# A change to a kernel

A Trainium2 kernel in Tile. Each change is traced through the code before it is run; then its result is given, and at the end why.

## The inputs

From the reference program:

~~~python
D_MODEL = 2048
BATCH = 1
SEQ = 512
DEPTH = 1
HEAD_DIM = 64
N_HEADS_SWA = 16
N_KV_SWA = 4
N_HEADS_FOX = 16
WINDOW = 128
BLOCK = 128
SWA_WIDTH = N_HEADS_SWA * HEAD_DIM
KV_WIDTH = N_KV_SWA * HEAD_DIM
FOX_WIDTH = N_HEADS_FOX * HEAD_DIM
MIX_WIDTH = SWA_WIDTH + FOX_WIDTH
IN_COLS = SWA_WIDTH + 2 * KV_WIDTH + 3 * FOX_WIDTH + N_HEADS_FOX
N_GROUPS = 4
EXPERTS_PER_GROUP = 8
N_EXPERTS = N_GROUPS * EXPERTS_PER_GROUP
TOP_K = 2
D_EXPERT = 512
MOE_BLOCK = 128
EPS = 1e-6
kernel_name = "hymba_swa_sink_fox_hier_moe_adaln"
_drawn_inputs = setup_inputs
def setup_inputs(seed: int = 0) -> dict:
    key = jax.random.key(seed)
    ks = jax.random.split(key, 20)
    f32 = jnp.float32
    L, D = DEPTH, D_MODEL
    def nrm(k, shape, s):
        return s * jax.random.normal(k, shape, f32)
    return {
        "x": nrm(ks[0], (BATCH, SEQ, D), 1.0),
        "c": nrm(ks[1], (BATCH, D), 1.0),
        "w_ada": nrm(ks[2], (L, D, 6 * D), 0.5 * D ** -0.5),
        "b_ada": nrm(ks[3], (L, 6 * D), 0.01),
        "norm_mix_g": 1.0 + nrm(ks[4], (L, D), 0.05),
        "w_in": nrm(ks[5], (L, D, IN_COLS), D ** -0.5),
        "b_forget": 4.0 + nrm(ks[6], (L, N_HEADS_FOX), 0.5),
        "sinks": nrm(ks[7], (L, N_HEADS_SWA), 1.0),
        "out_norm_swa_g": 1.0 + nrm(ks[8], (L, SWA_WIDTH), 0.05),
        "out_norm_fox_g": 1.0 + nrm(ks[9], (L, FOX_WIDTH), 0.05),
        "w_out": nrm(ks[10], (L, MIX_WIDTH, D), MIX_WIDTH ** -0.5),
        "norm_moe_g": 1.0 + nrm(ks[11], (L, D), 0.05),
        "w_group": nrm(ks[12], (L, D, N_GROUPS), D ** -0.5),
        "b_group": nrm(ks[13], (L, N_GROUPS), 0.01),
        "w_expert": nrm(ks[14], (L, D, N_EXPERTS), D ** -0.5),
        "b_expert": nrm(ks[15], (L, N_EXPERTS), 0.01),
        "w_gate": nrm(ks[16], (L, N_EXPERTS, D, D_EXPERT), D ** -0.5),
        "w_up": nrm(ks[17], (L, N_EXPERTS, D, D_EXPERT), D ** -0.5),
        "w_down": nrm(ks[18], (L, N_EXPERTS, D_EXPERT, D), D_EXPERT ** -0.5),
        "final_g": 1.0 + nrm(ks[19], (D,), 0.05),
    }
def setup_inputs(seed=0):
    import zlib
    import numpy as np
    out = dict(_drawn_inputs(seed))
    spreads = {}
    factors = {'b_ada': 3.551,
     'norm_mix_g': 2.959,
     'sinks': 13.091,
     'out_norm_swa_g': 4.308,
     'out_norm_fox_g': 4.455,
     'norm_moe_g': 2.947,
     'b_group': 8.0,
     'b_expert': 8.0}
    for name, (base, spread) in spreads.items():
        noise = np.random.default_rng([zlib.crc32(name.encode()), seed]).standard_normal(out[name].shape)
        drawn = base * np.exp(spread * noise) if base else spread * noise
        out[name] = __import__('jax').numpy.asarray(drawn.astype(out[name].dtype))
    for name, factor in factors.items():
        out[name] = (out[name] * factor).astype(out[name].dtype)
    return out
~~~

## The kernel

This version passes the check below. Parts that the changes do not touch are left out, as marked.

~~~python
from contextlib import ExitStack
from itertools import chain
import concourse.bass as bass
import concourse.tile as tile
from concourse import mybir
from concourse._compat import with_exitstack
F32 = mybir.dt.float32
F32R = mybir.dt.float32r
BF = mybir.dt.bfloat16
I32 = mybir.dt.int32
AF = mybir.ActivationFunctionType
OP = mybir.AluOpType
AX = mybir.AxisListType
T = 512
D = 2048
TB = 4
# ... lines 17 to 48 left out
):
    nc = tc.nc
    PSUM = bass.MemoryType.PSUM
    V, S, G, PE, SP = nc.vector, nc.scalar, nc.gpsimd, nc.tensor, nc.sync
# ... lines 53 to 65 left out
    big = ctx.enter_context(tc.tile_pool(name="big", bufs=1))
# ... lines 67 to 69 left out
    sb = att.enter_context(tc.tile_pool(name="start", bufs=1))
# ... lines 71 to 77 left out
    ident = big.tile([128, 128], F32, name="ident")
    G.memset(ident, 1.0)
    G.affine_select(ident, ident, pattern=[[-1, 128]], compare_op=OP.is_equal, fill=0.0, base=0,
# ... lines 81 to 90 left out
    V.tensor_scalar(csig, csig, 1.0, None, op0=OP.add)
# ... lines 92 to 105 left out
        V.scalar_tensor_tensor(dst, tmp, 1.5, dst, op0=OP.add, op1=OP.mult)
# ... lines 107 to 167 left out
    def mm3(o, lhi, llo, rhi, rlo, first, last, **kw):
        PE.matmul(o, lhi, rhi, start=first, stop=False, **kw)
        PE.matmul(o, lhi, rlo, start=False, stop=False, **kw)
        PE.matmul(o, llo, rhi, start=False, stop=last, **kw)
    hT_hi = fr.tile([128, 4, 4, T], F32R, tag="B", name="hT_hi")
    hT_lo = [big.tile([128, 4 * n, T], F32R, tag=f"C{i}", name=f"hT_lo{i}") for i, n in enumerate((3, 1))]
    def kt(ts, k, sl=slice(0, T)):
        return ts[k // 12][:, k % 12, sl]
    def proj_T(accs, hi, lo, cc, j, jj, o=0):
        for i, a in enumerate(accs):
            sl = slice(o + i * 128, o + (i + 1) * 128)
            mm3(a, hi[:, jj, sl], lo[:, jj, sl], hT_hi[:, cc, j, :], kt(hT_lo, 4 * cc + j),
                cc == 0 and j == 0, cc == 3 and j == 3)
    xt = [big.tile([128, D], F32, tag=f"A{tb}", name=f"xt{tb}") for tb in range(TB)]
    xT = [sb.tile([128, 4, T], F32, name=f"xT{i}") for i in range(4)]
    rsb = fr.tile([128, T], F32, tag="gacc1", name="rsb", bufs=1)
# ... lines 184 to 198 left out
    def columns():
        vt = ps.tile([128, 2, 24], F32, tag="tr", name="vt")
        for j in range(2):
            PE.transpose(vt[:, j, :], vrow[:, 128 * j:128 * j + 128], ident[:24, :24])
        V.tensor_copy(vecs.rearrange("p n (u j) -> p n u j", j=2), vt.rearrange("p j (n u) -> p n u j", n=3))
        gps = ps.tile([128, 16], F32, tag="tr", name="gps")
        PE.transpose(gps, grow, ident[:16, :16])
        V.tensor_copy(gout, gps)
    def begin():
        for tb in range(TB):
            SP.dma_start(xt[tb], x[tb * 128:(tb + 1) * 128, :])
        scr = fr.tile([128, 2, 1024], F32, tag="ga", name="sqscr")
        for tb in range(TB):
# ... lines 212 to 216 left out
            for i in range(4):
                tr = ps.tile([128, 4, 128], F32, tag=f"acc{(4 * tb + i) % 6}", name=f"xTp_{tb}_{i}")
                for j in range(4):
                    k = 4 * i + j
                    PE.transpose(tr[:, j, :], xt[tb][:, k * 128:(k + 1) * 128], ident)
                o = xT[i][:, :, tb * 128:(tb + 1) * 128]
# ... lines 223 to 226 left out
        V.tensor_reduce(ssx, sx2, axis=AX.X, op=OP.add)
        V.tensor_scalar(ssx, ssx, 1.0 / D, EPS, op0=OP.mult, op1=OP.add)
        rsqrt_(rsx, ssx, tsx)
    def norm_row():
        rb = ps.tile([128, T], F32, tag="tr", name="rb")
        for tb in range(TB):
            PE.matmul(rb[:, tb * 128:(tb + 1) * 128], rsx[:, tb:tb + 1].to_broadcast([128, 128]), ident,
# ... lines 234 to 243 left out
    def gemv(u0, u1):
        n = 256 * (u1 - u0)
        ks = slice(2 * u0, 2 * u1)
        per = 512 // n
        for sec, dst in ((0, shA), (1, scA)):
            gv = ps.tile([128, 512], F32, tag="gv", name=f"gv_{sec}_{u0}")[:, :n]
            cols = slice(sec * D + u0 * 256, sec * D + u1 * 256)
# ... lines 251 to 276 left out
    def make_h(u0, u1):
        for k in range(2 * u0, 2 * u1 + 1):
            if k < 2 * u1:
                v = xT[k // 4][:, k % 4, :]
                V.scalar_tensor_tensor(v, v, scA[:, k:k + 1], rsb, op0=OP.mult, op1=OP.mult)
                S.activation(hT_hi[:, k // 4, k % 4, :], v, AF.Identity, bias=shA[:, k:k + 1])
            if k > 2 * u0:
                i, j = divmod(k - 1, 4)
                V.scalar_tensor_tensor(kt(hT_lo, k - 1), xT[i][:, j, :], shA[:, k - 1:k], hT_hi[:, i, j, :].bitcast(F32),
# ... lines 286 to 306 left out
    for what in FILLS:
        for kind, i, *to in what:
            if kind == "q":
                items += cols_items(((512 + 128 * i, 128), (768 + 128 * i, 128)), True)
            elif kind == "h":
# ... lines 312 to 338 left out
        for cc in range(4):
# ... lines 340 to 357 left out
        for _ in prev:
# ... lines 359 to 367 left out
    sb = att.enter_context(tc.tile_pool(name="att", bufs=1, reuse_waits="tile"))
    tri = sb.tile([128, 128], F32, tag="k0", name="tri")
    G.memset(tri, 1.0)
    G.affine_select(tri, tri, pattern=[[1, 128]], compare_op=OP.is_ge, fill=0.0, base=0, channel_multiplier=-1)
    causal_b = sb.tile([128, 128], BF, name="causal_b")
    G.memset(causal_b, 0.0)
    G.affine_select(causal_b, causal_b, pattern=[[-1, 128]], compare_op=OP.is_ge, fill=-BIG, base=0,
                    channel_multiplier=1)
    dist = sb.tile([128, 256], BF, name="dist")
    G.iota(dist, pattern=[[-1, 256]], base=128, channel_multiplier=1, allow_small_or_imprecise_dtypes=True)
    G.affine_select(dist, dist, pattern=[[-1, 256]], compare_op=OP.is_ge, fill=BIG, base=128,
                    channel_multiplier=1)
    G.affine_select(dist, dist, pattern=[[1, 256]], compare_op=OP.is_ge, fill=BIG, base=-1,
                    channel_multiplier=-1)
    ident_b = sb.tile([128, 128], BF, name="ident_b")
    V.tensor_copy(ident_b, ident)
    HALVES = [(e, slice(64 * e, 64 * e + 64), slice(64 - 64 * e, 128 - 64 * e)) for e in range(2)]
# ... lines 385 to 397 left out
    kTa = fr.tile([128, 2, 2, T], F32R, tag="ga", name="kTa")
    kTl = [sb.tile([128, 2, T], F32R, tag=t, name=f"kTl_{t}") for t in ("q1", "l1")]
    qTa = {}
    def q_chunks(g, i):
        qTa[g, i] = big.tile([128, 2, 2, T], F32R, tag=f"A{2 + i}", name=f"qTa_{g}_{i}")
# ... lines 403 to 405 left out
    for _ in prev:
# ... lines 407 to 417 left out
    def bank(shape, name):
        return pb["pool"].tile(shape, F32, tag=pb["tag"], name=name, bufs=pb["bufs"])
    oT = [big.tile([128, 4, T], F32, tag=f"A{i}", name=f"oT{i}") for i in range(2)]
# ... lines 421 to 424 left out
    def transposed(name, evacs):
        banks = accs("acc", name)
        for q in range(8):
# ... lines 428 to 432 left out
            else:
                for i, evac in enumerate(evacs):
                    for j in range(2):
                        sl = slice(i * 128, (i + 1) * 128)
                        mm3(banks[i], hi[:, j, sl], lo[:, j, sl], hT_hi[:, 3, 2 + j, :], kt(hT_lo, 14 + j),
# ... lines 438 to 440 left out
    def natural(w, banks, evac):
        per = 512 // w
        views = []
        def mm(q, hi, lo, tb, j):
            cc, k = q // 2, 2 * (q % 2) + j
            sl = slice(tb * 128, (tb + 1) * 128)
            mm3(views[tb], hT_hi[:, cc, k, sl], kt(hT_lo, 4 * cc + k, sl), hi[:, j], lo[:, j],
# ... lines 448 to 469 left out
    def ada_side(seq, pool, btag, bn):
        def finish(sec, g, acc):
            if sec in (3, 4):
                cp = bank([128, 4], f"cm_{sec}_{g}")
# ... lines 474 to 481 left out
            else:
                sl = slice(g * 512, (g + 1) * 512)
                p = bank([128, 512], f"gr_{sec}_{g}")
# ... lines 485 to 488 left out
                held.append(lambda: S.activation(o[:, sl], p, AF.Copy))
                if not hold[0]:
                    held.pop()()
        for sec, g in seq:
# ... lines 493 to 498 left out
            for n in range(8):
                if n < 7:
                    ts.append(ada_load(sec, g, (n + 1) // 2, 2 * ((n + 1) % 2)))
                for j in range(2):
                    s = csil[:, n // 2, 2 * (n % 2) + j:2 * (n % 2) + j + 1]
                    E, a = ((V, acc), (G, acc1))[j]
                    if n == 0:
                        E.tensor_scalar(a, ts[n][:, j, :], s, None, op0=OP.mult)
                    elif j == 0:
                        V.scalar_tensor_tensor(a, ts[n][:, j, :], s, a, op0=OP.mult, op1=OP.add)
                    else:
                        S.activation(ts[n][:, j, :], ts[n][:, j, :], AF.Copy, scale=s)
                        G.tensor_add(a, a, ts[n][:, j, :])
                    yield
            G.tensor_add(acc, acc, acc1)
            if sec in (2, 5):
                (G if sec == 5 else V).tensor_add(acc[0:1, :], acc[0:1, :], brow)
# ... lines 516 to 522 left out
    cumT = fr.tile([128, T], F32R, tag="gacc1", name="cumT", bufs=1)
    pick = sb.tile([128, 16], F32R, name="pick")
    V.tensor_add(pick, ident[:, 0:16], ident[:, 32:48])
# ... lines 526 to 531 left out
        V.tensor_tensor(az, az, zf, op=OP.max)
        S.activation(az, az, AF.Exp, scale=-1.0)
        S.activation(az, az, AF.Ln, bias=1.0)
        V.tensor_scalar(zf, zf, 0.0, None, op0=OP.min)
        V.tensor_sub(zf, zf, az)
    def cumulate():
        cps = bank([128, TB, 16], "cps")
        for tb in range(TB):
# ... lines 540 to 542 left out
    def cumulated(fill):
# ... lines 544 to 548 left out
        t = bank([128, TB, 128], "cumT")
        for tb in range(TB):
            PE.transpose(t[:, tb, :], cum[:, tb, :], ident)
# ... lines 552 to 554 left out
    def finish_o(o, r, chunk, kind):
        v = oT[chunk // 4][:, chunk % 4, :]
        S.activation(v, o, AF.Copy)
        rb = bank([128, T], f"rb_{chunk}")
        for n in range(TB):
            for e in range(2):
                PE.matmul(rb[64 * e:64 * e + 64, n * 128:(n + 1) * 128], r[:, e, n:n + 1].to_broadcast([128, 64]), ident,
                          start=n == 0, stop=n == TB - 1)
        V.tensor_mul(v, v, rb)
        sq = sb.tile([128, T], F32, tag="P", name=f"sq_{chunk}", bufs=PB)
        last = chunk == 15
        if last:
            S.activation(sq, v, AF.Square)
        else:
            G.tensor_mul(sq, v, v)
        if kind not in ssq:
            ssq[kind] = sb.tile([128, T], F32, tag="ssq", name=f"ssq_{kind}", bufs=1)
            G.tensor_copy(ssq[kind], sq)
        else:
            (V if last else G).tensor_add(ssq[kind], ssq[kind], sq)
    class Unit:
        pass
    def swa_units(pairs):
        for p in pairs:
            o = pb["pool"].tile([128, T], F32, tag="o", name=f"oa_{p}")
            bias = {}
            nm = sb.tile([128, 4, 2, 4], F32, tag="nm", name=f"nma_{p}", bufs=2)
            for half in range(2):
                pts = []
                for e in range(2):
# ... lines 585 to 587 left out
                    def a1(u=u, h=h, half=half, e=e, g=g, hf=hf, bias=bias, nm=nm):
# ... lines 589 to 592 left out
                        s = bank([128, 2, 256], f"sa_{h}_{half}")
                        u.P = sb.tile([128, 2, 256], F32, tag="P", name=f"pa_{h}_{half}", bufs=PB)
                        u.w = [256 if 2 * half + b else 128 for b in range(2)]
                        for b in range(2):
                            n, w = 2 * half + b, u.w[b]
                            k0 = (n - 1) * 128 if n else 0
                            sl = slice(n * 128, (n + 1) * 128)
                            PE.matmul(s[:, b, :w], q[:, sl], k[:, k0:k0 + w], start=True, stop=False)
                            PE.matmul(s[:, b, :w], q[:, sl], kl[:, k0:k0 + w], start=False, stop=True)
# ... lines 602 to 610 left out
                    def a2(last=half and e, nm=nm):
                        if last:
                            V.tensor_add(nm[:, 1], nm[:, 1], nm[:, 2])
                            V.reciprocal(nm[:, 3], nm[:, 1])
                    def b_(u=u, h=h, half=half, pts=pts):
                        pt = sb.tile([128, 4, 128], F32, tag="PT", name=f"pta_{h}_{half}", bufs=PTB)
                        tp = bank([128, 4, 128], f"ta_{h}_{half}")
                        nb = 0
                        for b in range(2):
                            for kb in range(u.w[b] // 128):
                                PE.transpose(tp[:, nb, :], u.P[:, b, kb * 128:(kb + 1) * 128], ident)
# ... lines 622 to 624 left out
                    def c_(p=p, half=half, o=o, pts=pts, nm=nm):
                        plan = (((0, slice(0, 2), 0, 256), (1, slice(2, 3), 128, 128)) if half == 0 else
                                ((2, slice(1, 3), 256, 256), (1, slice(0, 1), 256, 128), (3, slice(3, 4), 384, 128)))
# ... lines 628 to 636 left out
    def fox_units(pairs, qk, vbs):
        for p in pairs:
            o = pb["pool"].tile([128, T], F32, tag="o", name=f"ob_{p}")
            bias = {}
            nm = sb.tile([128, 4, 2, 4], F32, tag="nm", name=f"nmb_{p}", bufs=2)
            for half in range(2):
                pts = {}
                for e in range(2):
                    for b in range(2):
                        u = Unit()
                        h = 2 * p + e
                        def pre(h=h, e=e, bias=bias):
                            bp = bank([128, T], f"bp_{h}")
                            PE.matmul(bp, pick[:, h:h + 1].to_broadcast([128, 128]), cumT, start=True, stop=True)
                            bias[e] = sb.tile([128, T], F32, tag="bias", name=f"bb_{h}", bufs=2)
                            S.activation(bias[e], bp, AF.Copy)
                        def a1(u=u, h=h, e=e, p=p, n=2 * half + b, bias=bias, nm=nm):
                            q, k, kl = qk[p]
                            sl = slice(n * 128, (n + 1) * 128)
                            w = u.w = (n + 1) * 128
                            s = bank([128, T], f"sb_{h}_{n}")
                            PE.matmul(s[:, :w], q[:, e, sl], k[:, e, :w], start=True, stop=False)
                            PE.matmul(s[:, :w], q[:, e, sl], kl[:, e, :w], start=False, stop=False)
# ... lines 660 to 665 left out
                        def a2(last=half and e and b, nm=nm):
                            if last:
                                V.reciprocal(nm[:, 3], nm[:, 1])
                        def b_(u=u, h=h, e=e, half=half, b=b, pts=pts):
# ... lines 670 to 672 left out
                            tp = bank([128, 4, 128], f"tb_{h}_{n}")
                            for kb in range(n + 1):
                                PE.transpose(tp[:, kb, :], u.P[:, kb * 128:(kb + 1) * 128], ident)
# ... lines 676 to 701 left out
        late, at = None, -1
# ... lines 703 to 739 left out
    def heads2(i):
        q, k, kl = qks[i] = [sb.tile(s, F32R, tag=f"{t}{i % 2}", name=f"{t}_{i}")
                             for t, s in (("q", [128, 2, T]), ("k", [128, 2, T]), ("l", [128, 2, T]))]
# ... lines 743 to 758 left out
    def norm_o(kind):
        sp = bank([128, TB], f"sp_{kind}")
        for tb in range(TB):
# ... lines 762 to 773 left out
    def row_of(kind):
        rp = bank([128, TB, 128], f"rp_{kind}")
        for tb in range(TB):
            PE.transpose(rp[:, tb, :], rs_o[kind][:, tb:tb + 1].to_broadcast([128, 128]), ident)
        rr = sb.tile([128, T], F32, tag="vb", name=f"rr_{kind}", bufs=2)
# ... lines 779 to 781 left out
    def spare():
        nm[0] += 1
        i = nm[0] % 3 == 0
        return sb.tile([128, T], F32, tag=("gacc", "gacc1")[i], name=f"m_{nm[0]}", bufs=2 - i)
    def mixed(k, rr):
# ... lines 787 to 789 left out
        (G if k < 8 else V).tensor_sub(kt(mx["lo"], k), m, mx["hi"][:, k, :].bitcast(F32))
    def out_kt(accs, hi, lo, n, j, tbs=range(4), first=0, last=15):
        k = 2 * n + j
        for tb in tbs:
            sl = slice(tb * 128, (tb + 1) * 128)
            mm3(accs[tb], mx["hi"][:, k, sl], kt(mx["lo"], k, sl), hi[:, j], lo[:, j], k == 0 or k == first, k == 15 or k == last)
# ... lines 796 to 798 left out
        SP.dma_start(x1[cc], x[:, cc * 512:(cc + 1) * 512].rearrange("(b p) f -> p b f", p=128))
    oacc = {}
    def out_first():
        rr = mx["rr"]
        for cc in range(3):
            oacc[cc] = accs4(f"op{cc}")
            for n in range(4):
                hi, lo = ws.get()
                if cc == 2 or n < 3:
                    for j in range(2):
                        k = 2 * n + j
                        if not cc and k + AH < 8:
                            mixed(k + AH, rr)
                        out_kt(oacc[cc], hi, lo, n, j)
                        if not cc and k in (4 - AH, 7 - AH):
                            load_x1(int(k == 7 - AH))
                        yield 2.6
                else:
                    for tb in range(TB):
                        for j in range(2):
                            out_kt(oacc[cc], hi, lo, n, j, (tb,), last=7)
                        m = spare()
                        V.tensor_mul(m, oacc[cc][tb], gates[0][:, cc * 512:(cc + 1) * 512])
                        G.tensor_add(x1[cc][:, tb, :], x1[cc][:, tb, :], m)
                        yield 1.3
    wrf = wr.rearrange("p c j e -> p (c j) e")
    def router(fill):
        for _ in side:
            pass
        while side_late:
            side_step()
        mx["hi"] = fr.tile([128, 16, T], F32R, tag="B", name="mx_hi")
        mx["lo"] = [big.tile([128, 4 * n, T], F32R, tag=f"C{i}", name=f"mx_lo{i}") for i, n in enumerate((3, 1))]
        rr = mx["rr"] = row_of("a")
        for k in range(AH):
            mixed(k, rr)
        bp = bank([128, 36], "bp")
        for k in range(16):
            PE.matmul(bp, flat(shM)[:, k:k + 1].to_broadcast([128, 128]), wrf[:, k, :], start=k == 0, stop=k == 15)
        V.tensor_add(brt, brt, bp)
        V.tensor_mul(wrf, wrf, flat(scM)[:, :, None].to_broadcast([128, 16, 36]))
    def cums(fill):
        cumulate()
        fill.take(2.6)
        cumulated(fill)
    def norm_a(fill):
        fill.take(8.0)
        norm_o("a")
    def more_o(fill):
        oT.extend(big.tile([128, 4, T], F32, tag=f"A{i}", name=f"oT{i}") for i in (2, 3))
    hooks = {2: cums, 4: more_o, 5: norm_a}
    total = lambda i: 2.56 * sum(to[0] - n if to else 8 for _, n, *to in FILLS[i])
    last6 = list(fox_units((6,), qks, vbs))
    f = attend([
        (swa_units(((0, 2), (1, 3), (4, 6), (5, 7))[i]) if i < 4 else
         fox_units((i - 4,), qks, vbs) if i < 10 else last6[:LAST], lambda i=i: Fill(fills(i), side, RATE), total(i),
         hooks.get(i))
        for i in range(11)
    ] + [(last6[LAST:] + list(fox_units((7,), qks, vbs)), lambda: Fill(out_first()), LAST_FILL, router)])
    f.take(2.6)
    norm_o("b")
    f.take(2.6)
    rr = row_of("b")
    f.take(2.6)
    mixed(8, rr)
    mixed(9, rr)
    f.drain()
    rest.close()
    pb["pool"] = pst.enter_context(tc.tile_pool(name="ps2", bufs=1, space=PSUM, reuse_waits="tile"))
    pb["tag"], pb["bufs"] = "t", 2
    for n in range(4, 7):
        hi, lo = ws.get()
        for j in range(2):
            if 2 * n + j + 2 < 16:
                mixed(2 * n + j + 2, rr)
            out_kt(oacc[2], hi, lo, n, j)
    load_x1(2)
    load_x1(3)
    att.close()
    mo = ctx.enter_context(tc.tile_pool(name="mo", bufs=1, reuse_waits="tile"))
# ... lines 879 to 884 stand in the diff
        return t.to_broadcast(shape)
    rs = sm([128, TB], "rs")
    ss3 = sm([128, TB], "ss3")
    iota = sm([128, 128], "iota")
    G.iota(iota, pattern=[[1, 128]], base=1, channel_multiplier=0, allow_small_or_imprecise_dtypes=True)
    down8 = sm([128, 8], "down8")
    G.iota(down8, pattern=[[-1, 8]], base=8, channel_multiplier=0, allow_small_or_imprecise_dtypes=True)
    off = sm([128, 2, 2, 8], "off")
    G.iota(off, pattern=[[0, 2], [SLOTS, 2], [0, 8]], base=1 - int(FAR), channel_multiplier=0,
           allow_small_or_imprecise_dtypes=True)
    before = sm([128, 128], "before", BF)
    G.memset(before, 1.0)
    G.affine_select(before, before, pattern=[[1, 128]], compare_op=OP.is_gt, fill=0.0, base=0, channel_multiplier=-1)
    ones_b = sm([128, 128], "ones_b", BF)
    G.memset(ones_b, 1.0)
    def rms_x1():
        ss = mo.tile([128, TB], F32, name="ss")
        V.scalar_tensor_tensor(ss, ss2[:, :, 3], 1.0 / D, ss3, op0=OP.mult, op1=OP.add)
        rsqrt_(rs, ss, mo.tile([128, TB], F32, name="ts_"))
    def cols_j(v, cc, tb):
        return v[cc][:, tb, :].rearrange("t (p j) -> t j p", j=4)
    class Tail:
        def __init__(self, cc, accs):
            self.cc, self.accs, self.m, self.xT = cc, accs, {}, {}
            self.last = cc == 3
            if self.last:
                self.lp4 = bank([128, TB, 36], "lp4")
        def mul(self, tb):
            sl = slice(self.cc * 512, (self.cc + 1) * 512)
            if self.last and tb % 2 == 0:
                two = big.tile([128, 2, 512], F32, tag=("whi", "wlo")[tb // 2], name=f"gx_{tb}", bufs=2)
                self.m[tb], self.m[tb + 1] = two[:, 0], two[:, 1]
            elif not self.last:
                self.m[tb] = mo.tile([128, 512], F32, tag="m", bufs=4, name=f"gx_{self.cc}_{tb}")
            m = self.m[tb]
            V.tensor_mul(m, self.accs[tb], gates[0][:, sl])
            V.tensor_add(x1[self.cc][:, tb, :], x1[self.cc][:, tb, :], m)
        def square(self, tb, scr):
            if self.last and tb == 3:
                v = x1[3][:, 3, :]
                V.tensor_tensor_reduce(scr, v, v, scale=1.0, scalar=0.0, op0=OP.mult, op1=OP.add, accum_out=ss2[:, 3, 3:4])
                return
            S.activation(scr, x1[self.cc][:, tb, :], AF.Square, accum_out=ss2[:, tb, self.cc:self.cc + 1])
        def tr(self, tb):
            name = f"x1T_{self.cc}_{tb}"
            t = pb["pool"].tile([128, 4, 128], F32, tag="op", name=name, bufs=2) if self.last else bank([128, 4, 128], name)
            xv = cols_j(x1, self.cc, tb)
            for j in range(4):
                PE.transpose(t[:, j, :], xv[:, j, :], ident)
            self.xT[tb] = mo.tile([128, 4, 128], F32, tag="m", name=f"x1Ts_{self.cc}_{tb}", bufs=4)
            if not self.last:
# ... lines 936 to 948 stand in the diff
                yield
                self.logit(tb)
                yield
    def out_last(t):
        hi, lo = ws.get()
        for tb in range(TB):
            for j in range(2):
                out_kt(t.accs, hi, lo, 7, j, (tb,))
            t.mul(tb)
            if t.last and tb == 3:
                t.square(3, t.m[3])
            if t.last and tb:
                t.tr(tb - 1)
                t.square(tb - 1, t.m[tb - 1])
                if tb > 1:
                    t.logit(tb - 2)
    side = ada_side([(5, g) for g in range(4)], mo, "m", 4)
    due = 0.0
    tail = Tail(2, oacc[2])
    out_last(tail)
    steps = iter(())
    bank6 = 4
    for cc, first in ((0, 4), (1, 4), (3, 0)):
        steps = chain(steps, tail.steps())
        ops = []
        for i in range(4):
            k = bank6 % 6
            bank6 += 1
            ops.append(ps.tile([128, 512], F32, tag=("accv", "acc")[k // 2], name=f"oq{cc}_{i}", bufs=2) if k < 4 else
                       pb["pool"].tile([128, 512], F32, tag="op", name=f"oq{cc}_{i}", bufs=2))
        tail = Tail(cc, ops)
        for n in range(first, 7):
            hi, lo = ws.get()
            for j in range(2):
                out_kt(ops, hi, lo, n, j, first=2 * first)
                if n > first or j:
                    next(steps, 0)
                    if j == 0:
                        side_step()
                due += 66 / 26.0
                while due >= 1:
                    due -= 1
                    next(side, None)
        if cc == 3:
            for _ in side:
                pass
            for _ in steps:
                pass
            V.tensor_reduce(ss3, ss2[:, :, 0:3], axis=AX.X, op=OP.add)
            V.tensor_scalar(ss3, ss3, 1.0 / D, EPS, op0=OP.mult, op1=OP.add)
        out_last(tail)
    tail.tr(3)
# ... lines 1001 to 1007 stand in the diff
    pst = ExitStack()
    ps = pst.enter_context(tc.tile_pool(name="ps3", bufs=1, space=PSUM, reuse_waits="tile"))
# ... lines 1010 to 1016 stand in the diff
        V.tensor_tensor(eq, v, bc(mx_[:, :, None], [128, TB, n]), op=OP.is_equal)
        V.tensor_mul(eq, eq, bc(down8[:, None, 8 - n:], [128, TB, n]))
        m = sm([128, TB], name + "m")
        V.tensor_reduce(m, eq, axis=AX.X, op=OP.max)
        V.tensor_tensor(eq, eq, bc(m[:, :, None], [128, TB, n]), op=OP.is_equal)
        return eq
    idle = ps.tile([128, 512], F32, tag="g", name="idle", bufs=2)
    def turn(n):
        for _ in range(n):
            PE.matmul(idle[:, :128], ident, ident, start=True, stop=True)
    turn(22)
    gl = lg[:, :, 0:4]
    gmax = sm([128, TB], "gmax")
    V.tensor_reduce(gmax, gl, axis=AX.X, op=OP.max)
    gsel = one_hot(gl, 4, gmax, "gsel")
    emul = mo.tile([128, TB, 4, 8], F32, tag="r1", name="emul")
    V.tensor_mul(emul, lg[:, :, 4:36].rearrange("p t (g e) -> p t g e", g=4), bc(gsel[:, :, :, None], [128, TB, 4, 8]))
    ein = mo.tile([128, TB, 8], F32, tag="ein", name="ein")
    V.tensor_reduce(ein, emul.rearrange("p t g e -> p t e g"), axis=AX.X, op=OP.add)
    m1 = sm([128, TB], "m1")
    V.tensor_reduce(m1, ein, axis=AX.X, op=OP.max)
    oh1 = one_hot(ein, 8, m1, "oh1")
    ein2 = mo.tile([128, TB, 8], F32, tag="ein2", name="ein2")
    V.scalar_tensor_tensor(ein2, oh1, -BIG, ein, op0=OP.mult, op1=OP.add)
    m2 = sm([128, TB], "m2")
    V.tensor_reduce(m2, ein2, axis=AX.X, op=OP.max)
    oh2 = one_hot(ein2, 8, m2, "oh2")
    oh = sm([128, TB, 8], "oh")
    V.tensor_add(oh, oh1, oh2)
    chosen_b = sm([128, TB, 4, 8], "chosen_b", BF)
    V.tensor_mul(chosen_b, bc(gsel[:, :, :, None], [128, TB, 4, 8]), bc(oh[:, :, None, :], [128, TB, 4, 8]))
    rk = ps.tile([128, TB, 32], F32, tag="g", name="rk", bufs=2)
    for tb in range(TB):
        for k in range(tb + 1):
            PE.matmul(rk[:, tb, :], before if k == tb else ones_b, chosen_b[:, k].rearrange("p g e -> p (g e)"),
                      start=k == 0, stop=k == tb)
    turn(8)
    place = sm([128, TB, 4, 8], "place")
    pf = place.rearrange("p t g e -> p t (g e)")
    V.scalar_tensor_tensor(place, chosen_b, FAR, bc(off.rearrange("p a b e -> p (a b) e")[:, None], [128, TB, 4, 8]),
                           op0=OP.mult, op1=OP.add)
    V.tensor_add(pf, pf, rk)
    slot = sm([128, TB, 2, 8], "slot")
    v1 = mo.tile([128, TB, 2, 8], F32, tag="v1", name="v1")
    place2 = place.rearrange("p t (a b) e -> p t a b e", b=2)
    def make_slots():
        p0, p1 = place2[:, :, :, 0, :], place2[:, :, :, 1, :]
        V.scalar_tensor_tensor(v1, p0, SLOTS + 0.5, p0, op0=OP.is_lt, op1=OP.mult)
        V.scalar_tensor_tensor(slot, p1, 2 * SLOTS + 0.5, p1, op0=OP.is_lt, op1=OP.mult)
        V.scalar_tensor_tensor(slot, v1, 0.0, slot, op0=OP.max, op1=OP.max)
    make_slots()
    cw = big.tile([128, 6144], F32, tag="C0", name="cw")
    XEA = cw[:, 0:2048].rearrange("p (c j s) -> p c j s", c=4, j=4)
    XEB = cw[:, 2048:5120].rearrange("p (h c j s) -> p h c j s", h=3, c=2, j=4)
    HID = cw[:, 5120:5632]
    XP = [big.tile([128, 2, 512], F32R, tag=t, name=f"xp_{t}", bufs=2) for t in ("whi", "wlo")]
    more_f = big.tile([128, 2, 512], F32, tag="whi", name="more_f", bufs=2)
    more_r = big.tile([128, 2, 512], F32R, tag="wlo", name="more_r", bufs=2)
    HT = more_f[:, 0, :].rearrange("p (f s) -> p f s", f=4)
    YT = [cw[:, 5632:6144], more_f[:, 1, :], big.tile([128, 512], F32, tag="wr", name="yt2"), HID]
    cr = big.tile([128, 4, 512], F32R, tag="C1", name="cr")
    OHS = cr[:, 0:2, :].rearrange("p a (b q s) -> p (a b) q s", b=2, q=2)
    ms = [mo.tile([128, 512], F32R, tag="m", name=f"mr{i}", bufs=4) for i in range(4)]
    YP = [(ms[2], ms[3]), (cr[:, 2, :], cr[:, 3, :])]
    nld = [0]
    def ring_tile():
        n = nld[0]
        nld[0] += 1
        if 8 <= n < 12 or 20 <= n < 24:
            return rp_.tile([128, 4, 512], F32, tag=f"x2{n % 12 - 8}", name=f"w{n}")
        k = n if n < 8 else n - 4 if n < 20 else n - 8
        return (mo, rp_)[k // 4 % 2].tile([128, 4, 512], F32, tag="w", name=f"w{n}", bufs=4)
    def wload(src, half=False):
        t = ring_tile()
        if half:
            SP.dma_start(t[:, :, 0:256], src[:, :, 0:256])
        else:
            SP.dma_start(t, src)
        return t
    def gate_up_src(w, e, cc):
# ... lines 1097 to 1101 left out
    class Pair:
        def __init__(self, n, experts, slot_col, w_col):
            self.n, self.experts, self.slot_col, self.w_col = n, experts, slot_col, w_col
        def load(self, last=False):
# ... lines 1106 to 1111 left out
            if not last:
# ... lines 1113 to 1119 left out
            if last:
                for e in range(2):
                    SP.dma_start(self.wd[3, e][:, :, 256:512], down_src(self.experts[e], 3)[:, :, 256:512])
        def oh_T(self):
            t = ps.tile([128, TB, 128], F32, tag="g", name=f"ohT_{self.n}", bufs=2)
            for tb in range(TB):
                PE.transpose(t[:, tb, :], OHS[:, tb, self.q, :].bitcast(F32), ident)
# ... lines 1127 to 1130 left out
        def gate_up(self, cc, between=None):
# ... lines 1132 to 1145 left out
        def hid_T(self):
            t = ps.tile([128, 4, 128], F32, tag="up", name=f"hT_{self.n}")
            for f in range(4):
                PE.transpose(t[:, f, :], HID[:, f * 128:(f + 1) * 128], ident)
# ... lines 1150 to 1168 left out
        def scatter4(self, dc, tbs=range(TB)):
            sl = slice(dc * 512, (dc + 1) * 512)
# ... lines 1171 to 1174 left out
            for o, tb in zip(os_, tbs):
                x2 = total(tb)[:, sl]
# ... lines 1177 to 1180 left out
        def last_y(self, i):
            c0, c1 = CHUNKS[i]
            dc, w = c0 // 512, c1 - c0
            sl = slice(c0 % 512, c0 % 512 + w)
            y = ps.tile([128, 512], F32, tag="y", name=f"y_{self.n}_{c0}", bufs=4)[:, :w]
            for k in range(4):
                for e in range(2):
                    PE.matmul(y[64 * e:64 * e + 64, :], HT[:, k, 64 * e:64 * e + 64], self.wd[dc, e][:, k, sl],
# ... lines 1189 to 1210 left out
    class Duo:
# ... lines 1212 to 1219 left out
        def choose(self):
            n = len(self.pairs)
            s = [128, TB, n, 128]
            for t in ((slice(0, 2), slice(2, 4)) if self.first else (slice(0, 4),)):
                h = [s[0], t.stop - t.start, *s[2:]]
                V.tensor_tensor(OHS[:, t, :n, :], bc(iota[:, None, None, :], h), bc(self.slots[:, t, :, None], h),
                                op=OP.is_equal)
        def split_x(self, h):
# ... lines 1228 to 1230 left out
            def block(tb):
                xv = cols_j(x1, h // 2, tb)[:, 2 * (h % 2):2 * (h % 2) + 2, :]
                s = rs[:, tb:tb + 1]
                S.activation(hi[tb], xv, AF.Identity, scale=s)
                if self.first and h == 0:
                    v = cw[:, 4096 + 256 * tb:4352 + 256 * tb].rearrange("t (j p) -> t j p", j=2)
                    S.activation(v, xv, AF.Identity, scale=s)
                    G.tensor_sub(lo[tb], v, hi[tb].bitcast(F32))
# ... lines 1239 to 1269 left out
        block, _, tb = cuts.pop(0)
# ... lines 1271 to 1274 left out
    def run_duos(duos, done=None, after=None):
        order = [(d, q) for d in duos for q in range(len(d.pairs))]
        prev = None
        for n, (duo, q) in enumerate(order):
# ... lines 1279 to 1291 left out
            elif nxt:
                nxt.choose()
                nxt.split_x(0)
            for cc in range(4):
# ... lines 1296 to 1305 left out
                elif not q and not own and cc < 3:
                    duo.gather(cc + 5)
                if prev:
                    if cc < 2 or not final:
                        prev.scatter4(cc, range(TB) if cc < 3 else range(2))
                    elif cc == 2:
# ... lines 1312 to 1314 left out
            if p.done:
                S.activation(tf[:, 0:1], rs[:, 0:1], AF.Sqrt)
# ... lines 1317 to 1336 left out
    def last_norm(cols, tb=0):
# ... lines 1338 to 1345 left out
        V.tensor_reduce(sf, sf5, axis=AX.X, op=OP.add)
        V.tensor_scalar(sf, sf, 1.0 / D, EPS, op0=OP.mult, op1=OP.add)
        rsqrt_(rf, sf, tf)
        for tb in range(TB):
            y = ring_tile()
            for h in range(2):
                sl = slice(h * 1024, (h + 1) * 1024)
                yv = flat(y)[:, sl]
                V.scalar_tensor_tensor(yv, total(tb)[:, sl], rf[:, tb:tb + 1], fg[:, sl], op0=OP.mult, op1=OP.mult)
                SP.dma_start(out[tb * 128:(tb + 1) * 128, sl], yv)
# ... lines 1356 to 1373 left out
    over = sm([128, T // SLOTS - 1], "over")
    more = sm([128, 1], "more", I32)
    def weights():
# ... lines 1377 to 1379 left out
        V.tensor_reduce(most, cntp, axis=AX.X, op=OP.max)
        V.tensor_scalar(over, iota[:, 0:T // SLOTS - 1], float(SLOTS), None, op0=OP.mult)
        V.tensor_tensor(over, over, bc(most, [128, T // SLOTS - 1]), op=OP.is_lt)
        V.tensor_reduce(most, over, axis=AX.X, op=OP.add)
        V.tensor_copy(more, most)
        gex = sm([128, TB, 4], "gex")
        V.tensor_sub(gex, gl, bc(gmax[:, :, None], [128, TB, 4]))
        S.activation(gex, gex, AF.Exp)
        gsum = sm([128, TB], "gsum")
        V.tensor_reduce(gsum, gex, axis=AX.X, op=OP.add)
# ... lines 1390 to 1395 left out
        V.tensor_scalar(w1, w2, 1.0, None, op0=OP.add)
# ... lines 1397 to 1399 left out
        wtok = mo.tile([128, TB, 8], F32, tag="ein", name="wtok")
        wtk2 = mo.tile([128, TB, 8], F32, tag="ein2", name="wtk2")
        V.tensor_mul(wtok, oh1, bc(w1[:, :, None], [128, TB, 8]))
        V.tensor_mul(wtk2, oh2, bc(w2[:, :, None], [128, TB, 8]))
# ... lines 1404 to 1407 left out
        V.tensor_mul(wpair, bc(gp[:, :, :, None], [128, TB, 2, 8]), bc(wtok[:, :, None, :], [128, TB, 2, 8]))
    run_duos(duos, last_norm, weights)
    rounds = nc.values_load(more[0:1, 0:1], min_val=0, max_val=T // SLOTS - 1)
    with tc.For_i(0, rounds, 1):
        V.tensor_scalar(place, place, -float(SLOTS), None, op0=OP.add)
        for tb in range(TB):
# ... lines 1414 to 1455 left out
~~~

## The check

Each version is built for the chip and then run in the instruction-level simulator with its race detector on. The run must end, and the outputs must be finite and agree with the reference within bounds. A version can fail by a data race, a semaphore race, a deadlock, NaN or inf, wrong values, a read of memory that it has not written, or a refusal by the build. The simulator fills memory that was never written with NaN and refuses most reads of bytes that still belong to an earlier tile. Tile gives a tile its slot at its first write; tiles of one tag take their slots in the order in which the code first writes them, while other ready work may be reordered; a deadlock over slots is found when the kernel is built. The race detector takes semaphore waits and drains, with what follows from them, as order. Queue order serves between TensorE's matmuls and transposes, except in the row-tile case below; on another engine it does not order a compute instruction's write after an earlier compute instruction's read, whatever the distance. It also counts as data races, when nothing orders them, two engines on one PSUM bank and 32-partition quadrant, reads included; two matmuls from different row tiles of one tiling mode into one bank and quadrant; and two Pool instructions in which different Q7 cores both read or both write the same 16 partitions, the cores being counted from each operand's start partition. A wait on an engine's compute instruction covers its earlier compute instructions. Most reads of SBUF or PSUM bytes last written under another tensor's name are refused, padding included.

## Change 1, to the kernel above

~~~diff
--- before.py
+++ after.py
@@ -879,6 +879,12 @@
     gm = mo.tile([128, D], F32, name="gm")
     ss2 = mo.tile([128, TB, 4], F32, name="ss2")
     lg = mo.tile([128, TB, 36], F32, name="lg")
+    lgT = mo.tile([128, T], F32, name="lgT")
+    G.memset(lgT, 0.0)
+    both = mo.tile([128, 36], F32, name="both")
+    G.memset(both, 0.0)
+    for e in (0, 64):
+        G.tensor_copy(both[e:e + 36, :], ident[e:e + 36, e:e + 36])
     def sm(shape, name, dt=F32):
         return mo.tile(shape, dt, name=name)
     def bc(t, shape):
@@ -936,13 +942,23 @@
                 self.square(tb, flat(self.xT[tb]))
             S.activation(self.xT[tb], t, AF.Copy)
         def logit(self, tb):
-            lp = self.lp4[:, tb, :] if self.last else bank([128, 36], f"lp_{self.cc}_{tb}")
+            sl = slice(tb * 128, (tb + 1) * 128)
+            if self.last:
+                lp = self.lp4[:, tb, :]
+                PE.matmul(lp, lgT[:, sl], both, start=True, stop=False)
+                for j in range(4):
+                    PE.matmul(lp, self.xT[tb][:, j, :], wrf[:, self.cc * 4 + j, :], start=False, stop=j == 3)
+                return
+            lp = bank([128, 128], f"lp_{self.cc}_{tb}")
             for j in range(4):
-                PE.matmul(lp, self.xT[tb][:, j, :], wrf[:, self.cc * 4 + j, :], start=j == 0, stop=j == 3)
-            if self.cc == 2:
-                V.tensor_copy(lg[:, tb, :], lp)
-            elif not self.last:
-                V.tensor_add(lg[:, tb, :], lg[:, tb, :], lp)
+                e = 64 * (j % 2)
+                PE.matmul(lp[e:e + 36, :], wrf[:, self.cc * 4 + j, :], self.xT[tb][:, j, :], start=j < 2, stop=j > 1)
+            for e in (0, 64):
+                o = lgT[e:e + 36, sl]
+                if self.cc == 2:
+                    V.tensor_copy(o, lp[e:e + 36, :])
+                else:
+                    V.tensor_add(o, o, lp[e:e + 36, :])
         def steps(self):
             for tb in range(TB):
                 self.tr(tb)
@@ -1001,7 +1017,7 @@
     tail.logit(2)
     rms_x1()
     tail.logit(3)
-    V.tensor_add(lg, lg, tail.lp4)
+    V.tensor_mul(lg, tail.lp4, bc(rs[:, :, None], [128, TB, 36]))
     pst.close()
     frt.close()
     rp_ = ctx.enter_context(tc.tile_pool(name="wring", bufs=1, side="right", reuse_waits="tile"))
@@ -1010,7 +1026,6 @@
     pb["pool"], pb["tag"], pb["bufs"], hold[0] = ps, "y", 4, True
     while side_late:
         side_step()
-    V.tensor_mul(lg, lg, bc(rs[:, :, None], [128, TB, 36]))
     V.tensor_add(lg, lg, bc(brt[:, None, :], [128, TB, 36]))
     def one_hot(v, n, mx_, name):
         eq = sm([128, TB, n], name)
~~~

### Trace

1. The diff, hunk by hunk.
- Hunk 1: pool `mo` gains `lgT` [128, 512] F32 and `both` [128, 36] F32. GpSimd clears both, then copies `ident[e:e + 36, e:e + 36]` into `both[e:e + 36, :]` for e = 0 and 64.
- Hunk 2: for cc = 2, 0, 1, `logit` swaps the operands, writes `lp` [128, 128] (tag "t", bufs 2) at partitions 0..35 and 64..99, and gathers into `lgT`. For cc = 3, one matmul `lgT[:, sl]` × `both` opens the group in `lp4`, followed by four matmuls with `start=False`.
- Hunk 3: `lg = lg + lp4` becomes `lg = lp4 * rs`.
- Hunk 4: the later `lg * rs` on VectorE is removed.

2. Is the arithmetic the same? A matmul computes lhsT.T @ rhs. With lhsT = `wrf[:, k, :]` [128, 36] and rhs = `xT[tb][:, j, :]` [128, 128], the output is [36 logits, 128 tokens], the transpose of the old `lp`. The last tail computes out[t, n] = Σp lgT[p, t]·both[p, n] = lgT[n, t] + lgT[64 + n, t], which joins both halves. Rows 36..63 and 100..127 are zero in both operands because of the two memsets, so no NaN enters. The tails run in the order 2, 0, 1, 3, so `tensor_copy` at cc = 2 comes first and two adds follow. The sum is the old one.

3. Do the two interleaved groups in `lp` clear each other's bits? The Trainium skill, "PSUM — Partial Sum Buffer", states that a first matmul clears the bits of the whole bank over the quadrants it writes, and that groups in different quadrants are independent.
- j = 0: start, partitions 0..35, quadrants 0 and 1.
- j = 1: start, partitions 64..99, quadrants 2 and 3.
- j = 2: adds onto j = 0, whose bits j = 1 did not clear.
- j = 3: adds onto j = 1.
All four have K = 128, so they share one row tile, and they start at columns 0 and 64. VectorE reads only `lp[e:e + 36, :]`, which these matmuls wrote. The groups are disjoint by quadrant and both sums survive.

4. Does `start=True` per block damage `lp4`? `lp4` is 4 × 36 × 4 = 576 bytes, one bank. PE order of `logit` in the last tail: tb 0 at loop trip 2, tb 1 at trip 3, then `tail.logit(2)`, `tail.logit(3)`. Each group is five consecutive matmuls and ends before the next start; a start clears bits and leaves data. Block 0's columns 0..35 stay readable. `for _ in steps: pass` under `if cc == 3` traces every add into `lgT` before `out_last(tail)`, so the reads see complete sums.

5. Slots of tag "t": `lp4` holds one of two slots only from its first write, in `logit(0)` of the last tail. By then the cc = 1 steps are traced, and each `lp` is released after its two VectorE reads. `lp` grows from 144 to 512 bytes, still inside one bank. No new cycle over slots forms.

6. Operands of the VectorE lines. `V.tensor_add(o, o, lp[e:e + 36, :])` has one SBUF input and one PSUM input, both starting at e. `V.tensor_mul(lg, tail.lp4, bc(rs...))` has one PSUM input, and `rms_x1()` writes `rs` two lines earlier. `lg` is now first written here, in full, before `V.tensor_add(lg, lg, bc(brt...))`. The removed multiply carried the dependence on `rs`, and the new multiply carries it. The side generators are drained before that write; `lg` has a tag of its own in `mo`, so the later slot assignment for `lg` waits on nothing new. `G.memset(lgT)` followed by a VectorE write is a cross-engine dependence on one tile, which Tile covers with a semaphore.

7. The new Pool instructions and their neighbours. The Trainium skill, "GPSIMD Engine Reference", warns that consecutive Pool instructions are no barrier between Q7 cores. The check counts cores from each operand's start partition, and flags different cores that both read or both write the same 16 partitions.
- `G.memset(both)`: start 0, core k writes 16k..16k+15.
- Copy e = 0: cores 0..2 read `ident` 0..35 and write `both` 0..35, the same cores as the memset.
- Copy e = 64: cores 0..2 read `ident` 64..99 and write `both` 64..99, which the memset wrote with cores 4..6.
The two copies touch disjoint partitions of both tensors, so they form no pair with each other.

8. Is memset against copy e = 64 ordered? They write the same bytes of one tile, a write after write that Tile tracks; whether it sets a semaphore or relies on queue order for Pool against Pool is a builder matter that no printed line shows. If the rule concerns shared bytes only, this is the single pair at stake, and a wait closes it.

9. Does the rule reach Pool instructions on other tiles? As worded it speaks of the same 16 partitions. Neighbours of copy e = 64 on Pool: `G.memset(lgT)` before it, and `G.iota(iota)`, `G.iota(down8)`, `G.iota(off)`, `G.memset(before)`, `G.affine_select(before, before, ...)`, `G.memset(ones_b)` after it, all starting at partition 0, so cores 4..6 write partitions 64..111. Those after it share no tile with the copy, so no data dependence orders them. `G.tensor_copy(ssq...)` and the adds of `ada_side` read those partitions with cores 4..6 too, though at other bytes. Every printed Pool instruction of the earlier version starts at partition 0, so this copy is the first with a shifted core count. On `ident` itself, the printed Pool reader is `G.affine_select(ident, ident, ...)`, which also writes `ident`, so each copy's read of `ident` is a read after write that Tile tracks; later cross-engine waits, which are plentiful over the attention phase, can cover it too. The pairs on other tiles count under the wide reading, which is how the check words it.

10. Space: `mo` grows by 2048 + 160 bytes a partition, the 144 of `both` being padded to 160. The total cannot be formed, since several pool and tile definitions are left out. A 36-partition operand from partition 64 spans quadrants 2 and 3 and starts on a quadrant edge.

11. Weighing. Values, PSUM bits, first writes and slots all close on printed lines. Two possible faults remain: a Pool race at `G.tensor_copy(both[64:100, :], ident[64:100, 64:100])` against `G.memset(both, 0.0)` or its neighbours on cores 4..6, and a refusal for space over 2.2 KB. Neither is certain from the printed code. The riskiest new access is that copy; its pair with `G.memset(both, 0.0)` is closed by the write-after-write dependence on the same tile, which Tile is charged with ordering. The forecast is a pass, with a data race as the next likeliest outcome.

Verdict before the run: it passes the check (chance of passing: 66 in 100).

### Result

The version passed the check. It also gave the right result on a Trainium2 chip.

## Why change 1 passed

A near version failed with a data race:

~~~text
PsumBankConflict: PSUM bank conflict (core 0): PE WRITE(lp4_7732) and the earlier PE WRITE(lp4_7732) both use PSUM bank 6, partitions 0-31, and nothing orders them: the earlier instruction is PE instruction #4494 and engine PE is only synchronized with PE instructions through #4479. PSUM collision: two Tensor Engine matmuls from different row tiles (stationary operands at SBUF partitions 0 and 64, tiling mode 64x128) write the same PSUM bank quadrant (partitions 0-127 and 0-127) without ordering. The PE array runs different row tiles of one tiling mode concurrently; on trn2 this is NRT error 1004 (PSUM_COLLISION) at 4 or more fp32 columns per matmul and silently wrong sums at 1-2 columns.
[cut]
~~~

From that version to this one:

~~~diff
--- before.py
+++ after.py
@@ -881,4 +881,9 @@
     lg = mo.tile([128, TB, 36], F32, name="lg")
     lgT = mo.tile([128, T], F32, name="lgT")
+    G.memset(lgT, 0.0)
+    both = mo.tile([128, 36], F32, name="both")
+    G.memset(both, 0.0)
+    for e in (0, 64):
+        G.tensor_copy(both[e:e + 36, :], ident[e:e + 36, e:e + 36])
     def sm(shape, name, dt=F32):
         return mo.tile(shape, dt, name=name)
@@ -941,6 +946,5 @@
             if self.last:
                 lp = self.lp4[:, tb, :]
-                for e in (0, 64):
-                    PE.matmul(lp, lgT[e:e + 36, sl], ident[e:e + 36, e:e + 36], start=e == 0, stop=False)
+                PE.matmul(lp, lgT[:, sl], both, start=True, stop=False)
                 for j in range(4):
                     PE.matmul(lp, self.xT[tb][:, j, :], wrf[:, self.cc * 4 + j, :], start=False, stop=j == 3)
~~~

The tightest place is where the last tail joins the two halves of `lgT` in `lp4`. The near version did this with `PE.matmul(lp, lgT[e:e + 36, sl], ident[e:e + 36, e:e + 36], ...)` for e = 0 and 64. The message names two writes to `lp4` whose stationary operands start at partitions 0 and 64, tiling mode 64x128, which fits this pair. Both write 36 columns on partitions 0-127 of bank 6.

The rule comes from the message and the check: queue order does not serve between TensorE matmuls of different row tiles of one tiling mode in one bank and quadrant. The Trainium skill, "PSUM — Partial Sum Buffer", agrees and reports error 1004 from 4 fp32 columns up.

`PE.matmul(lp, lgT[:, sl], both, start=True, stop=False)` removes the pair. It contracts over all 128 partitions from partition 0, like the four matmuls that follow it. `both` holds identity blocks at rows 0..35 and 64..99, so the one matmul adds both halves. The contraction also reads rows 36..63 and 100..127, which `G.memset(lgT, 0.0)` and `G.memset(both, 0.0)` write.

The writes to `lp[e:e + 36, :]` also use 0 and 64, but as output partitions: K is 128 and the quadrants (0-1, 2-3) are disjoint. The chip run of the changed version gave the right result.

The trace in hindsight. Steps 2 to 4 carried the outcome: the zeroed rows, the disjoint quadrants and the consecutive groups all hold. Step 8's "single pair" is too narrow: `G.affine_select(ident, ident, ...)` and the copy for e = 64 also read the same bytes of `ident` with different cores, a pair that step 9 takes up.

The row-tile test was applied only to `lp` (step 3). Step 4 checked bits in `lp4` but did not ask which row tile `lgT[:, sl]` uses, and that is where the near version raced. Step 11 ranked the Pool copy riskiest instead.

Step 8 rested on unseen builder behaviour and step 10 on left-out pools. Step 6's drained side work passed over `while side_late: side_step()`, which follows the write of `lg` and whose body is left out. The pass settles both open doubts for this version: no Pool race was reported on `both`, and the 2208 bytes fit.

To carry over. Where a change adds matmuls into one PSUM tile, check the start partition and K of each stationary operand: short-K operands at partitions 0 and 64 are different row tiles and, in one tiling mode and with nothing ordering them, collide in a shared bank and quadrant. A single 128-row matmul avoids this, provided every row it contracts over has been written, with zeros in the unused ones.
